# Scratch space for the squares of the final norm's first two quarters inside the expert round loop

A Trainium2 kernel in raw Bass, reviewed for correctness before it was run.

## The reference

~~~python
import math
import jax, jax.numpy as jnp
from jax import lax
import numpy as np
D_MODEL = 1024
BATCH = 1
SEQ = 256
DEPTH = 1
DEC_BATCH = 8
DEC_SEQ = 1
PAST_LEN = 2048
PAGE_SIZE = 128
D_CONV = D_MODEL
CONV_W = 3
N_RET_HEADS = 4
RET_DK = D_MODEL // N_RET_HEADS
RET_DV = 2 * RET_DK
RET_QK = N_RET_HEADS * RET_DK
RET_VDIM = N_RET_HEADS * RET_DV
RET_CHUNK = 128
ROPE_BASE = 10000.0
N_EXPERTS = 32
TOP_K = 4
D_FF = D_MODEL
SWIGLU_ALPHA = 1.702
SWIGLU_LIMIT = 7.0
EXPERT_BLOCK = 128
NORM_EPS = 1e-5
SPLIT_WIDTHS = (D_CONV, D_CONV, D_CONV, RET_QK, RET_QK, RET_VDIM, RET_VDIM, D_MODEL, D_MODEL)
N_IN_COLS = sum(SPLIT_WIDTHS)
kernel_name = "hybrid_conv_retention_moe_step"
def rmsnorm(x, g):
    x32 = x.astype(jnp.float32)
    y = x32 * lax.rsqrt(jnp.mean(x32 * x32, axis=-1, keepdims=True) + NORM_EPS)
    return (y * g.astype(jnp.float32)).astype(x.dtype)
def rotary(x, pos):
    half = x.shape[-1] // 2
    inv = ROPE_BASE ** (-jnp.linspace(0.0, 1.0, half, dtype=jnp.float32))
    ang = pos.astype(jnp.float32)[:, None] * inv[None, :]
    cos = jnp.cos(ang)[None, :, None, :]
    sin = jnp.sin(ang)[None, :, None, :]
    x32 = x.astype(jnp.float32)
    x1, x2 = x32[..., :half], x32[..., half:]
    return jnp.concatenate([x1 * cos - x2 * sin, x1 * sin + x2 * cos], axis=-1)
def retention_chunkwise(q, k, v, s0):
    B, L, H, DK = q.shape
    DV = v.shape[-1]
    C = math.gcd(L, RET_CHUNK)
    n = L // C
    log_g = jnp.log1p(-jnp.exp2(-5.0 - jnp.arange(H, dtype=jnp.float32)))
    pos = jnp.arange(C, dtype=jnp.float32)
    diff = pos[:, None] - pos[None, :]
    decay_mask = jnp.where(diff >= 0, jnp.exp(jnp.maximum(diff, 0.0)[None] * log_g[:, None, None]), 0.0)
    q_decay = jnp.exp((pos + 1.0)[None, :] * log_g[:, None])[..., None]
    k_decay = jnp.exp((C - 1.0 - pos)[None, :] * log_g[:, None])[..., None]
    chunk_decay = jnp.exp(C * log_g)[:, None, None]
    def to_chunks(t):
        return t.reshape(B, n, C, H, t.shape[-1]).transpose(1, 0, 3, 2, 4)
    qc, kc, vc = to_chunks(q), to_chunks(k), to_chunks(v.astype(jnp.float32))
    def step(S, inp):
        qb, kb, vb = inp
        scores = jnp.einsum('bhqd,bhkd->bhqk', qb, kb) * decay_mask
        intra = jnp.einsum('bhqk,bhkv->bhqv', scores, vb)
        cross = jnp.einsum('bhqd,bhdv->bhqv', qb * q_decay, S)
        S_new = chunk_decay * S + jnp.einsum('bhkd,bhkv->bhdv', kb * k_decay, vb)
        return S_new, intra + cross
    s_final, out = lax.scan(step, s0.astype(jnp.float32), (qc, kc, vc))
    out = out.transpose(1, 0, 3, 2, 4).reshape(B, L, H, DV)
    return out, s_final.astype(s0.dtype)
def short_conv(u, buf, w):
    L = u.shape[1]
    full = jnp.concatenate([buf.astype(u.dtype), u], axis=1)
    y = w[0] * full[:, 0:L]
    for i in range(1, CONV_W):
        y = y + w[i] * full[:, i:i + L]
    return y, full[:, -(CONV_W - 1):]
def mixer(xn, pos, conv_buf, ret_state, w_in, conv_w, w_a, w_b, w_o):
    B, L, _ = xn.shape
    proj = jnp.einsum('bld,dc->blc', xn, w_in)
    idx = [int(i) for i in np.cumsum(SPLIT_WIDTHS)[:-1]]
    cb, cc, ch, q, k, v, g, ga, gb = jnp.split(proj, idx, axis=-1)
    conv_out, conv_new = short_conv(cc * ch, conv_buf, conv_w)
    o_a = jnp.einsum('blc,cd->bld', cb * conv_out, w_a)
    qh = rotary(q.reshape(B, L, N_RET_HEADS, RET_DK), pos)
    kh = rotary(k.reshape(B, L, N_RET_HEADS, RET_DK), pos) * (RET_DK ** -0.5)
    vh = v.reshape(B, L, N_RET_HEADS, RET_DV)
    r, ret_new = retention_chunkwise(qh, kh, vh, ret_state)
    r = r * lax.rsqrt(jnp.mean(r * r, axis=-1, keepdims=True) + NORM_EPS)
    r = (jax.nn.silu(g.astype(jnp.float32)) * r.reshape(B, L, RET_VDIM)).astype(xn.dtype)
    o_b = jnp.einsum('blv,vd->bld', r, w_b)
    merged = jax.nn.sigmoid(ga) * o_a + jax.nn.sigmoid(gb) * o_b
    return jnp.einsum('bld,de->ble', merged, w_o), conv_new, ret_new
def expert_ffn(xb, w1, b1, w2, b2):
    h = xb @ w1 + b1
    gate, up = h[:, :D_FF], h[:, D_FF:]
    gate = jnp.minimum(gate, SWIGLU_LIMIT)
    up = jnp.clip(up, -SWIGLU_LIMIT, SWIGLU_LIMIT)
    glu = gate * jax.nn.sigmoid(SWIGLU_ALPHA * gate)
    return ((up + 1.0) * glu) @ w2 + b2
def moe_ffn(x, w_router, b_router, w_e1, b_e1, w_e2, b_e2):
    shp = x.shape
    xt = x.reshape(-1, D_MODEL)
    T = xt.shape[0]
    logits = xt.astype(jnp.float32) @ w_router.astype(jnp.float32) + b_router.astype(jnp.float32)
    top_vals, top_idx = lax.top_k(logits, TOP_K)
    gates = jax.nn.softmax(top_vals, axis=-1)
    TK = T * TOP_K
    flat_e = top_idx.reshape(TK)
    order = jnp.argsort(flat_e, stable=True)
    sorted_e = flat_e[order]
    counts = jnp.zeros((N_EXPERTS,), jnp.int32).at[flat_e].add(1)
    padded = (counts + EXPERT_BLOCK - 1) // EXPERT_BLOCK * EXPERT_BLOCK
    pad_end = jnp.cumsum(padded)
    pad_start = pad_end - padded
    start = jnp.cumsum(counts) - counts
    dest = pad_start[sorted_e] + jnp.arange(TK, dtype=jnp.int32) - start[sorted_e]
    n_blocks = -(-TK // EXPERT_BLOCK) + N_EXPERTS
    rows = n_blocks * EXPERT_BLOCK
    token_of = (order // TOP_K).astype(jnp.int32)
    row_token = jnp.zeros((rows,), jnp.int32).at[dest].set(token_of)
    block_expert = jnp.minimum(
        jnp.searchsorted(pad_end, jnp.arange(n_blocks, dtype=jnp.int32) * EXPERT_BLOCK, side='right'),
        N_EXPERTS - 1).astype(jnp.int32)
    xb = xt[row_token].reshape(n_blocks, EXPERT_BLOCK, D_MODEL)
    def run_block(args):
        blk, e = args
        return expert_ffn(blk, w_e1[e], b_e1[e], w_e2[e], b_e2[e])
    yb = lax.map(run_block, (xb, block_expert)).reshape(rows, D_MODEL)
    y_assign = yb[dest] * gates.reshape(TK)[order][:, None].astype(x.dtype)
    y = jnp.zeros((T, D_MODEL), x.dtype).at[token_of].add(y_assign.astype(x.dtype))
    return y.reshape(shp)
def layer(x, pos, conv_buf, ret_state, norm1, w_in, conv_w, w_a, w_b, w_o,
          norm2, w_router, b_router, w_e1, b_e1, w_e2, b_e2):
    m, conv_new, ret_new = mixer(rmsnorm(x, norm1), pos, conv_buf, ret_state, w_in, conv_w, w_a, w_b, w_o)
    h = x + m
    h = h + moe_ffn(rmsnorm(h, norm2), w_router, b_router, w_e1, b_e1, w_e2, b_e2)
    return h, conv_new, ret_new
def setup_inputs(seed: int = 0) -> dict:
    key = jax.random.key(seed)
    ks = jax.random.split(key, 20)
    f32 = jnp.float32
    nrm = lambda k, s, sc: jax.random.normal(k, s, f32) * sc
    return {
        "x_prompt": nrm(ks[0], (BATCH, SEQ, D_MODEL), 1.0),
        "x_sample": nrm(ks[1], (DEC_BATCH, DEC_SEQ, D_MODEL), 1.0),
        "state_conv": nrm(ks[2], (DEPTH, DEC_BATCH, CONV_W - 1, D_CONV), 0.5),
        "state_ret": nrm(ks[3], (DEPTH, DEC_BATCH, N_RET_HEADS, RET_DK, RET_DV), 0.1),
        "norm1": 1.0 + nrm(ks[4], (DEPTH, D_MODEL), 0.02),
        "w_in": nrm(ks[5], (DEPTH, D_MODEL, N_IN_COLS), D_MODEL ** -0.5),
        "conv_w": nrm(ks[6], (DEPTH, CONV_W, D_CONV), CONV_W ** -0.5),
        "w_a": nrm(ks[7], (DEPTH, D_CONV, D_MODEL), D_CONV ** -0.5),
        "w_b": nrm(ks[8], (DEPTH, RET_VDIM, D_MODEL), RET_VDIM ** -0.5),
        "w_o": nrm(ks[9], (DEPTH, D_MODEL, D_MODEL), D_MODEL ** -0.5),
        "norm2": 1.0 + nrm(ks[10], (DEPTH, D_MODEL), 0.02),
        "w_router": nrm(ks[11], (DEPTH, D_MODEL, N_EXPERTS), D_MODEL ** -0.5),
        "b_router": nrm(ks[12], (DEPTH, N_EXPERTS), 0.01),
        "w_e1": nrm(ks[13], (DEPTH, N_EXPERTS, D_MODEL, 2 * D_FF), D_MODEL ** -0.5),
        "b_e1": nrm(ks[14], (DEPTH, N_EXPERTS, 2 * D_FF), 0.02),
        "w_e2": nrm(ks[15], (DEPTH, N_EXPERTS, D_FF, D_MODEL), D_FF ** -0.5),
        "b_e2": nrm(ks[16], (DEPTH, N_EXPERTS, D_MODEL), 0.02),
        "norm_f": 1.0 + nrm(ks[17], (D_MODEL,), 0.02),
    }
def reference(x_prompt, x_sample, state_conv, state_ret, norm1, w_in, conv_w, w_a, w_b, w_o,
              norm2, w_router, b_router, w_e1, b_e1, w_e2, b_e2, norm_f):
    B, L = x_prompt.shape[0], x_prompt.shape[1]
    pos_p = jnp.arange(L, dtype=jnp.int32)
    pos_s = PAST_LEN + jnp.arange(x_sample.shape[1], dtype=jnp.int32)
    h_p, h_s = x_prompt, x_sample
    conv_p_l, ret_p_l, conv_s_l, ret_s_l = [], [], [], []
    for l in range(DEPTH):
        conv0 = jnp.zeros((B, CONV_W - 1, D_CONV), x_prompt.dtype)
        ret0 = jnp.zeros((B, N_RET_HEADS, RET_DK, RET_DV), state_ret.dtype)
        h_p, cp, rp = layer(h_p, pos_p, conv0, ret0, norm1[l], w_in[l], conv_w[l], w_a[l], w_b[l], w_o[l],
                            norm2[l], w_router[l], b_router[l], w_e1[l], b_e1[l], w_e2[l], b_e2[l])
        h_s, cs, rs = layer(h_s, pos_s, state_conv[l], state_ret[l], norm1[l], w_in[l], conv_w[l], w_a[l],
                            w_b[l], w_o[l], norm2[l], w_router[l], b_router[l], w_e1[l], b_e1[l], w_e2[l], b_e2[l])
        conv_p_l.append(cp); ret_p_l.append(rp); conv_s_l.append(cs); ret_s_l.append(rs)
    y_prompt = rmsnorm(h_p, norm_f)
    y_sample = rmsnorm(h_s, norm_f)
    conv_prompt = jnp.stack(conv_p_l)
    ret_prompt = jnp.stack(ret_p_l)
    conv_sample = jnp.stack(conv_s_l)
    ret_sample = jnp.stack(ret_s_l)
    return (y_prompt, y_sample, conv_prompt, ret_prompt, conv_sample, ret_sample)
_drawn_inputs = setup_inputs
def setup_inputs(seed=0):
    import zlib
    import numpy as np
    out = dict(_drawn_inputs(seed))
    spreads = {}
    factors = {'b_router': 2.813, 'b_e1': 5.501, 'b_e2': 6.277, 'norm_f': 2.87}
    for name, (base, spread) in spreads.items():
        noise = np.random.default_rng([zlib.crc32(name.encode()), seed]).standard_normal(out[name].shape)
        drawn = base * np.exp(spread * noise) if base else spread * noise
        out[name] = __import__('jax').numpy.asarray(drawn.astype(out[name].dtype))
    for name, factor in factors.items():
        out[name] = (out[name] * factor).astype(out[name].dtype)
    return out
~~~

## The kernel before

This version passed the check below.

Parts that the change does not touch are left out, as marked.

~~~python
import concourse.bass as bass
from concourse import mybir
from contextlib import ExitStack
import numpy as np
F32 = mybir.dt.float32
BF16 = mybir.dt.bfloat16
I32 = mybir.dt.int32
ALU = mybir.AluOpType
ACT = mybir.ActivationFunctionType
AX = mybir.AxisListType
D = 1024
LP = 256
NS = 8
T = LP + NS
TT = 3
ROWS = (128, 128, NS)
KD = D // 128
H = 4
DK = D // H
DV = 2 * DK
NV = DV // 128
PAST = 2048
E = 32
TOP = 4
SLOTS = 64
PAIRS = E // 2
MAX_ROUNDS = -(-T // SLOTS)
ALPHA = 1.702
LIMIT = 7.0
EPS = 1e-5
PRIMED = 1
ADDS = 5
ADD_BANKS = (3, 6, 7, 4, 2)
TURN_BANKS = (5, 3)
Y_BANKS = (4, 2)
ADD_TILES = ((0, 0), (0, 1), (1, 0), (1, 1))
TILE_ORDER = (2, 0, 1)
SPLITS = ((0, 2, 0, D), (0, 0, 0, D), (1, 2, 0, D), (1, 0, 0, D),
          (0, 1, 0, D // 2), (0, 1, D // 2, D), (1, 1, 0, D // 2), (1, 1, D // 2, D))
RANKED = 4096.0
RING = 12
CH = 2048
MIXER_CHUNKS = 5 * RING
# ... lines 44 to 46 left out
PAIR_CHUNKS = 2 * (W1_CHUNKS + W2_CHUNKS)
WIDE = W1_KS * 2 * D
SLOT_CHUNKS = WIDE // CH
RING_SLOTS = RING // SLOT_CHUNKS
WIDE_SLOTS = RING_SLOTS + 2
FIRST_ORDER = (0, 1, 2, 3, 6, 4, 5, 7, 8, 9, 10, 11)
COUNTED = PAIR_CHUNKS - 4
SPARE_PAIRS = 2
SPARE_PARTS = 5
QUARTERS = 4
QUARTER_BANKS = (2, 0, 1, 2)
C_ID = 0
C_TRI = C_ID + 128
C_KDEC = C_TRI + 128
C_SLOT = C_KDEC + 2 * H
C_THR = C_SLOT + SLOTS
C_PICK = C_THR + MAX_ROUNDS
C_COS = C_PICK + E + 2
C_SIN, C_COSK, C_SINK = C_COS + T, C_COS + 2 * T, C_COS + 3 * T
C_MASK = C_COS + 4 * T
N_CONST = C_MASK + H * LP
TABLE_PARTS = (0, C_COS, C_MASK, N_CONST)
W_CB, W_CC, W_CH, W_Q, W_K, W_V, W_G, W_GA, W_GB = (0, 1024, 2048, 3072, 4096, 5120, 7168, 9216, 10240)
# ... lines 70 to 136 left out
FILLING, ROUND_FILLINGS = round_of_fillings()
LOOP_FILLINGS = 2 * PAIR_CHUNKS // WIDE_SLOTS
# ... lines 139 to 164 left out
PROJ_BANKS = 3
RS_BANK, TURN_BANK, SUM_BANK = 3, 4, 5
DEFERRED = (2, 3)
STEP_EVERY = 6.2
SUMMED = 4
VALUES_TO_STEP = 18.0
CONV_ORDER = (("cc", 0), ("ch", 0), ("cc", 1), ("cb", 0), ("ch", 1))
# ... lines 172 to 251 left out
        elif what in ("out", "st"):
            use((what, which[0], 0), 6)
            use((what, which[0], 1), 7)
        elif what == "ct":
            use(event, TURN_BANK)
    use(("wo", 2, 0), 4)
    for t in range(2):
        for c in range(2):
            use(("wo", t, c), 2 * t + c)
    use(("hT", 2, 0), 0)
    for n, (t, g) in enumerate([(0, 0), (0, 1), (1, 0), (1, 1)]):
        use(("hT", t, g), 5 + n % 3)
    use("logits", 1)
    use("last_logits", 6)
    use("rank", 2)
    use("count", 1)
    for i, h in enumerate(DEFERRED):
        use(("st", h, 0), (0, 3)[i])
        use(("st", h, 1), (4, 2)[i])
    return plan, count
def build(nc, a, o):
    order = mixer_order()
    plan, uses = bank_plan(order)
    ctx = ExitStack()
    with ctx:
        def sb(name, shape, dt=F32):
            return ctx.enter_context(nc.sbuf_tensor(name, shape, dt))
        def sem(name):
            return ctx.enter_context(nc.semaphore(name))
        ring = sb("ring", [128, RING, CH])
        hx = sb("hx", [128, TT, D])
        cst = sb("cst", [128, N_CONST])
        par = sb("par", [128, KD, N_PAR])
        ones = sb("ones", [128, 128])
        stat = sb("stat", [128, 16])
        sums3 = sb("sums3", [128, 2, QUARTERS + 2])
        router = sb("router", [128, KD, E])
        router_b = sb("router_b", [128, E])
        rg = sb("rg", [128, 2, TT, E + 2])
        rgc = sb("rgc", [128, 2, TT, 2])
        rounds_i = sb("rounds_i", [128, 1], I32)
        hs = sb("hs", [128, D // 4])
        arena = sb("arena", [128, 21700])
        def view(at, *dims):
            n = int(np.prod(dims))
            assert at + n <= 21700
            v = arena[:, at:at + n]
            if len(dims) == 2:
                v = v.rearrange("p (a b) -> p a b", a=dims[0])
            if len(dims) == 3:
                v = v.rearrange("p (a b c) -> p a b c", a=dims[0], b=dims[1])
            return v
        xnT = view(0, KD, T)
        xsT = view(2112, KD, 32)
        rT = view(2368, H * NV, T)
        x_raw = view(2368, KD, T)
        x_gained = view(4480, KD, T)
        x_squares = view(10816, KD, T)
        cos_r, sin_r = view(15100, T), view(15364, T)
        sg = view(6592, 2, 4, T)
        qT = view(8704, 4, T)
        kT = view(9760, 4, T)
        rot = view(10816, 4, T)
        v_sb = view(11872, 2, DV)
        values = [v_sb, v_sb, v_sb, view(14000, 2, DV)]
        vs_sb = view(12896, 128)
        ktok = view(13024, 2, DK)
        sc = view(13536, 384)
        st = view(14000, 2, DV)
        sq = view(15100, NV, T)
        rinv = view(16160, T)
        rq = hx[:, 0:2, :].rearrange("p a (b v) -> p (a b) v", b=2)
        one_col = view(21576, 63)
        qv = view(21640, 2, 2 * NS)
        ks = view(17448, 2, 2 * NS)
        S = [view(17480 + 1024 * n, 2, DV) for n in range(3)]
        vb = [view(20552 + 512 * n, DV) for n in range(2)]
        cc = view(8704, 4, T)
        U = view(9760, 4, T + 2)
        cv = view(10824, 4, T)
        aT = view(11880, KD, T)
        ctok = view(14000, D)
        merged = view(6592, KD, T)
        gas = merged
        gbs = view(8704, KD, T)
        xn2 = [view(0, D), cst[:, C_COS:C_COS + D], view(1024, D)]
        hT = view(8704, KD, T)
        ws = view(0, D)
        route = view(14400, 20, E)
        squares2 = [view(10816, D), view(10816 + 3 * D // 2, D), view(18144, D)]
        xp = view(10816, 3 * 2 * D // 2).bitcast(BF16).rearrange("p (t n d) -> p t n d", n=3, t=2)
        spare = [hx[:, 2, :], view(15072, D), cst[:, C_COS + D:C_COS + 2 * D]]
        spare_low, spare_high = view(17120, 512), view(19168, 512)
        v_kept = [view(15072, 2, DV), view(16096, 2, DV)]
        k_kept = [view(17120, 2, DK), view(17632, 2, DK)]
        st_kept = [view(18144, 2, DV), cst[:, C_COS:C_COS + D].rearrange("p (k v) -> p k v", k=2)]
        xps = view(13888, D // 2).bitcast(BF16)
        P = view(2048, TT * 2 * SLOTS // 2).bitcast(BF16).rearrange("p (t s) -> p t s", s=SLOTS)
        Pg = view(14400, TT * 2, SLOTS)
        pick = view(2240, SLOTS).bitcast(BF16).rearrange("p (e s) -> p e s", e=2)
        xgT = view(0, KD, 128)
        gcl = view(1024, 512)
        ucl = view(1536, 512)
        sig = view(17632, 512)
        acts = ucl
        squares3 = view(10816, 5, 256)
        y_gained = view(16096, D // 2)
        actT = view(16096, 2, 512)
        ysb = view(18144, D)
        pgT = view(21344, LP + 32)
        n2b = cst[:, C_COS + D:C_COS + 2 * D]
        b2 = view(17148, D)
        b1 = view(18172, 2 * D)
        bp = view(20320, D).bitcast(BF16)
        P32 = view(10560, 2, SLOTS)
        bp2 = view(19808, D // 2).bitcast(BF16)
        bias_rest = view(10816, 2 * D)
        bias_part = view(12864, D).bitcast(BF16)
        wide_slots = [ring[:, 2 * SLOT_CHUNKS * n:2 * SLOT_CHUNKS * (n + 1), :].rearrange("p a n -> p (a n)")
                      for n in range(RING_SLOTS // 2)] + [view(2368, 2 * WIDE)]
        slots = [wide_slots[n // 2][:, WIDE * (n % 2):WIDE * (n % 2 + 1)] for n in range(WIDE_SLOTS)]
        same_row, nfs, nfb = slots[0][:, 0:128], slots[0][:, 128:384], slots[0][:, 384:384 + D]
        tri_b = sb("tri_b", [128, 128], BF16)
        ones_b = sb("ones_b", [128, 128], BF16)
        sel_b = sb("sel_b", [128, TT, E], BF16)
        rs_t = sb("rs_t", [128, 128])
        sample_part = view(10816 + 3 * D // 2, 3 * D // 2).bitcast(BF16).rearrange("p (n d) -> p n d", n=3)
        psum = [ctx.enter_context(nc.psum_tensor(f"bank{n}", [128, 512], F32)) for n in range(8)]
        cos, sin = cst[:, C_COS:C_COS + T], cst[:, C_SIN:C_SIN + T]
        cosk, sink = cst[:, C_COSK:C_COSK + T], cst[:, C_SINK:C_SINK + T]
        ident = cst[:, C_ID:C_ID + 128]
        tri = cst[:, C_TRI:C_TRI + 128]
        slot_no = cst[:, C_SLOT:C_SLOT + SLOTS]
        def mask(h, n):
            return cst[:, C_MASK + h * LP:C_MASK + h * LP + n]
        v_kept_dram = nc.dram_tensor("v_kept", (len(DEFERRED), 128, 2, DV), F32, kind="Internal").ap()
        k_kept_dram = nc.dram_tensor("k_kept", (len(DEFERRED), 128, 2, DK), F32, kind="Internal").ap()
        v_dram = nc.dram_tensor("v_decode", (H, NS, DV), F32, kind="Internal").ap()
        chunk = [sem(f"chunk{n}") for n in range(RING)]
        slot_in = [chunk[SLOT_CHUNKS * n] for n in range(RING_SLOTS)] + [sem("rT_slot_in"), sem("merged_slot_in")]
        slot_base = [MIXER_CHUNKS // RING] * RING_SLOTS + [0, 0]
        chunk_used = sem("chunk_used")
        piece = [[chunk[SLOT_CHUNKS * ((W2_FS - 1) * c + n) + 1] for n in range(W2_FS - 1)] for c in range(W2_CHUNKS)] \
            + [[sem(f"piece{c}_{n}") for n in range(W2_FS - 1)] for c in range(W2_CHUNKS)]
        piece_base = [MIXER_CHUNKS // RING] * W2_CHUNKS + [0] * W2_CHUNKS
        quarter_done, quarter_combined, quarter_added = sem("quarter_done"), sem("quarter_combined"), sem("quarter_added")
        quarter_lo, quarter_hi, quarter_squared = sem("quarter_lo"), sem("quarter_hi"), sem("quarter_squared")
        filled = [sem(f"filled{n}") for n in range(8)]
        emptied = [sem(f"emptied{n}") for n in range(8)]
        x_in = [sem(f"x_in{t}") for t in range(TT)]
        cst_in = [sem(f"cst_in{n}") for n in range(3)]
        par_in, router_in, router_ready, row0_out = sem("par_in"), sem("router_in"), sem("router_ready"), sem("row0_out")
        const_set = sem("const_set")
        raw_in = [sem(f"raw_in{n}") for n in range(2)]
        first_w = [[sem(f"first_w{j}_{n}") for n in range(2)] for j in range(3)]
        x_squared, x_summed, xg_ready, xn_ready = sem("x_squared"), sem("x_summed"), sem("xg_ready"), sem("xn_ready")
        xsT_ready = sem("xsT_ready")
        dve = sem("dve")
        qk_ready = sem("qk_ready")
        vs_out = [sem("vs_out0"), sem("vs_out1")]
        gate_sig, st_out = sem("gate_sig"), sem("st_out")
        qs_ready = sem("qs_ready")
        S_in = [sem(f"S_in{n}") for n in range(3)]
        S_out = [sem(f"S_out{n}") for n in range(3)]
        vb_in = [sem(f"vb_in{n}") for n in range(2)]
        S_scaled, S_new, S_read = sem("S_scaled"), sem("S_new"), sem("S_read")
        rq_half, rq_ready, rq_used = sem("rq_half"), sem("rq_ready"), sem("rq_used")
        sq_ready, sq_half, sq_sum = sem("sq_ready"), sem("sq_half"), sem("sq_sum")
        rT_ready, ctok_out, merged_ready = sem("rT_ready"), sem("ctok_out"), sem("merged_ready")
        saved, kept_in, kept_read = sem("saved"), sem("kept_in"), sem("kept_read")
        kept_out = sem("kept_out")
        spare_in = sem("spare_in")
        prepared = sem("prepared")
        late_in = sem("late_in")
        sumsq2, mean2, root2 = sem("sumsq2"), sem("mean2"), sem("root2")
        part_ready, rest_ready, parts_zero = sem("part_ready"), sem("rest_ready"), sem("parts_zero")
        h_decode, xps_ready = sem("h_decode"), sem("xps_ready")
        xn2_ready, below_max, gate_exp = sem("xn2_ready"), sem("below_max"), sem("gate_exp")
        selected, routed, rounds_ready = sem("selected"), sem("routed"), sem("rounds_ready")
        first_hot = sem("first_hot")
        cols_ready, pick_ready, pick_read, P_ready = sem("cols_ready"), sem("pick_ready"), sem("pick_read"), sem("P_ready")
        gathered, xg_lo, xg_hi = sem("gathered"), sem("xg_lo"), sem("xg_hi")
        pg_turned, pgT_ready = sem("pg_turned"), sem("pgT_ready")
        up_done, g_clip, u_clip, sig_ready, ug_ready, act_ready = (sem("up_done"), sem("g_clip"), sem("u_clip"),
                                                                   sem("sig_ready"), sem("ug_ready"), sem("act_ready"))
        act_turned, actT_ready, down_done = sem("act_turned"), sem("actT_ready"), sem("down_done")
        y_ready, y_hi_ready = sem("y_ready"), sem("y_hi_ready")
        combined, added, round_done = sem("combined"), sem("added"), sem("round_done")
        hs_zero, hs_ready, tail_in, pad_zero = sem("hs_zero"), sem("hs_ready"), sem("tail_in"), sem("pad_zero")
        hs_squared, hs_summed, hs_root, hs_inv, hs_out = (sem("hs_squared"), sem("hs_summed"), sem("hs_root"), sem("hs_inv"),
                                                          sem("hs_out"))
        mean3, root3, inv3 = sem("mean3"), sem("root3"), sem("inv3")
        gained, y_scaled, y_last, y_out = sem("gained"), sem("y_scaled"), sem("y_last"), sem("y_out")
        block = ctx.enter_context(nc.Block())
        def fill(pe, name):
            bank, n = plan[name]
            if n > 1:
                pe.wait_ge(emptied[bank], n - 1)
            return psum[bank]
        def fills(ins, name):
            ins.then_inc(filled[plan[name][0]], 1)
        def read(eng, name):
            bank, n = plan[name]
            eng.wait_ge(filled[bank], n)
            return psum[bank]
        def empties(ins, name):
            ins.then_inc(emptied[plan[name][0]], 1)
        def was_read(eng, name):
            bank, n = plan[name]
            eng.wait_ge(emptied[bank], n)
        def was_filled(eng, name):
            bank, n = plan[name]
            eng.wait_ge(filled[bank], n)
        by_quarter = hx[:, 0:2, :].rearrange("p t (c q n) -> p t c q n", c=2, q=QUARTERS)
        def quarter_is_done(eng, r, it, q):
            if q % 2 == 0:
                eng.wait_ge(quarter_done, 2 * r + q // 2 + 1)
            elif q == 1:
                eng.wait_ge(chunk_used, COUNTED * it + COUNTED)
            else:
                eng.wait_ge(down_done, 2 * it + 2)
        def bank_of_quarter(t, q):
            return psum[((6, 7), (4, 5))[t][q % 2]][:, 0:256]
        def bank_of_logits(t):
            return "last_logits" if t == 1 else "logits"
        w_mixer, w_pairs = a["w_mixer"], a["w_pairs"]
        @block.sync
        def _(sp):
            def load_tables(n):
                c = slice(TABLE_PARTS[n], TABLE_PARTS[n + 1])
                sp.dma_start(cst[:, c], a["tables"][:, c]).then_inc(cst_in[n], 16)
            mixer = [last for *_, last in mixer_parts()]
# ... lines 484 to 521 left out
            def load_spare(pair, parts):
                src = w_pairs[pair, PAIR_CHUNKS // 2 - 1][:, WIDE:2 * WIDE]
                for part in parts:
                    if part < len(spare):
                        dst, c = spare[part], slice(D * part, D * (part + 1))
                    else:
                        at = D * len(spare) + 512 * (part - len(spare))
                        dst, c = (spare_low, spare_high)[part - len(spare)], slice(at, at + 512)
                    sp.dma_start(dst, src[:, c]).then_inc(spare_in, 16)
            def load_pair(it, pair, number, fresh=False):
                def is_free(n):
# ... lines 533 to 550 left out
                for n in FIRST_ORDER if number == 0 else range(PAIR_CHUNKS):
# ... lines 552 to 560 left out
                    at = slot_of(number, n)
                    dst = slots[at]
                    if number == PAIRS - 1 and n >= PAIR_CHUNKS - 2 * W2_CHUNKS:
                        is_free(n)
                        mine_in = piece[n - (PAIR_CHUNKS - 2 * W2_CHUNKS)]
                        for f in range(W2_FS):
                            sp.dma_start(dst[:, D * f:D * (f + 1)], mine[:, D * f:D * (f + 1)])\
                                .then_inc(mine_in[f] if f < W2_FS - 1 else slot_in[at], 16)
                    elif not is_wide(number):
# ... lines 570 to 576 left out
                        is_free(n)
                        sp.dma_start(dst, mine).then_inc(slot_in[at], 16)
                        if number == 0 and fresh and n == 4:
                            was_filled(sp, ("hT", 2, 0))
# ... lines 581 to 618 left out
        def _(pool):
# ... lines 620 to 681 left out
            def rest(i):
# ... lines 683 to 686 left out
                if part == 0:
                    src, dst = xn2[t][0:n, lo:hi], xn2[t][0:n, lo:hi]
                else:
                    src, dst = xn2[t][0:n, lo:hi], xp[:, t, 2, lo:hi] if t < 2 else sample_part[0:n, 2, :]
                    pool.wait_ge(rest_ready, SPLITS.index((0, t, lo, hi)) + 1)
                pool.tensor_tensor(dst, src, is_part, ALU.subtract).then_inc(rest_ready, 1)
            for i in range(4):
                rest(i)
# ... lines 695 to 719 left out
        def _(ac):
# ... lines 721 to 730 left out
            for event in order:
# ... lines 732 to 800 left out
                    was_read(ac, ("rsT", h))
                    for g in range(2):
                        was_read(ac, ("out", h, g))
                    if h >= 1:
                        was_filled(ac, ("ss", h - 1))
                    ac.activation(sq[:, :, :], rT[:, NV * h:NV * (h + 1), :], ACT.Square).then_inc(sq_ready, 1)
                elif what == "ss":
                    bank = read(ac, event)
                    if h >= 1:
                        ac.wait_ge(rT_ready, h)
                    empties(ac.activation(rinv[:, :], bank[:, 0:T], ACT.Sqrt, scale=1.0 / DV, bias=stat[:, 15:16]), event)
                elif what == "ct":
                    bank = read(ac, event)
                    if h == 0:
                        was_filled(ac, ("out", H - 1, 1))
                        ac.wait_ge(saved, 32 * len(DEFERRED))
                    empties(ac.activation(ctok[0:NS + 2, 512 * h:512 * (h + 1)], bank[0:NS + 2, :], ACT.Copy), event)
                    if h == 1:
                        for g in range(2):
                            was_read(ac, ("ct", g))
                        ac.dma_start(o["conv_prompt"][0, 0], ctok[0:2, :]).then_inc(ctok_out, 16)
                        ac.dma_start(o["conv_sample"][0, :, 1, :], ctok[2:2 + NS, :]).then_inc(ctok_out, 16)
                elif what == "proj":
                    (name, g), j = which
                    if name == "g":
                        bank = read(ac, event)
                        if j == 0 and g >= 2:
                            ac.wait_ge(rT_ready, g - 1)
                        ac.activation(sg[:, g % 2, j, :], bank[:, 0:T], ACT.Sigmoid).then_inc(gate_sig, 1)
                    elif name == "cc":
                        bank = read(ac, event)
                        if g == 1:
                            was_read(ac, ("proj", ("ch", 0), j))
                        empties(ac.activation(cc[:, j, :], bank[:, 0:T], ACT.Copy), event)
                    elif name in ("ga", "gb"):
                        bank = read(ac, event)
                        if name == "ga" and j == 0:
                            ac.wait_ge(rT_ready, H - 1 + g)
                        if (name, g, j) == ("gb", 0, 0):
                            was_filled(ac, ("proj", ("wa", 1), 3))
                        dst = (gas if name == "ga" else gbs)[:, 4 * g + j, :]
                        empties(ac.activation(dst, bank[:, 0:T], ACT.Sigmoid), event)
            def norm2(t):
                n = ROWS[t]
                ac.activation(squares2[t][0:n, :], hx[0:n, t, :], ACT.Square, accum_out=stat[0:n, t:t + 1]).then_inc(sumsq2, 1)
                ac.wait_ge(mean2, TILE_ORDER.index(t) + 1)
                ac.activation(stat[:, 6 + t:7 + t], stat[:, 3 + t:4 + t], ACT.Sqrt).then_inc(root2, 1)
            def split(part, t, lo=0, hi=D):
                n = ROWS[t]
                if part == 0:
                    ac.wait_ge(xn2_ready, TILE_ORDER.index(t) + 1 + (1 if lo else 0))
                else:
                    ac.wait_ge(rest_ready, SPLITS.index((0, t, lo, hi)) + 1)
                dst = xp[:, t, part, lo:hi] if t < 2 else sample_part[0:n, part, :]
                ac.activation(dst, xn2[t][0:n, lo:hi], ACT.Copy).then_inc(part_ready, 1)
            use = ("wo", 2, 0)
            bank = read(ac, use)
            for j in range(4):
                ins = ac.activation(ws[0:NS, 256 * j:256 * (j + 1)], bank[32 * j:32 * j + NS, 0:256], ACT.Copy)
            empties(ins, use)
            ac.wait_ge(h_decode, 1)
            norm2(2)
            ac.wait_ge(hs_zero, 1)
            for j in range(4):
                ac.activation(hs[32 * j:32 * j + NS, :], hx[0:NS, 2, 256 * j:256 * (j + 1)], ACT.Copy).then_inc(hs_ready, 1)
            for c in range(2):
                was_read(ac, ("wo", 0, c))
            norm2(0)
            ac.wait_ge(parts_zero, 1)
            split(0, 2)
            split(0, 0)
            bank = read(ac, ("hT", 0, 1))
            empties(ac.activation(hT[:, 4:8, 0:128], bank[:, :].rearrange("p (k q) -> p k q", k=4), ACT.Copy), ("hT", 0, 1))
            split(1, 2)
            split(1, 0)
            ac.wait_ge(rest_ready, SPLITS.index((1, 2, 0, D)) + 1)
            ac.wait_ge(part_ready, SPLITS.index((1, 2, 0, D)) + 1)
            for part in range(3):
                ac.activation(xps[32 * part:32 * part + NS, :], sample_part[0:NS, part, :], ACT.Copy).then_inc(xps_ready, 1)
            for c in range(2):
                was_read(ac, ("wo", 1, c))
            ac.wait_ge(xps_ready, 3)
            norm2(1)
            split(0, 1, 0, D // 2)
            split(0, 1, D // 2, D)
            def low_half(g):
                ac.wait_ge(gathered, 2 * g + (1 + PRIMED))
                ac.activation(xgT[:, 0:4, :], psum[6][:, :].rearrange("p (k s) -> p k s", k=4), ACT.Copy).then_inc(xg_lo, 1)
            def state_half(i, g):
                ac.activation(st_kept[i][:, g, :], read(ac, ("st", DEFERRED[i], g))[:, :], ACT.Copy).then_inc(kept_read, 1)
            ac.wait_ge(xn2_ready, 4)
            state_half(0, 0)
            state_half(0, 1)
            low_half(0)
            ac.wait_ge(below_max, 1)
            ac.activation(route[:, 3:6, :], route[:, 3:6, :], ACT.Exp).then_inc(gate_exp, 1)
            split(1, 1, 0, D // 2)
            split(1, 1, D // 2, D)
            ac.wait_ge(rest_ready, len(SPLITS))
            state_half(1, 0)
            state_half(1, 1)
            ac.wait_ge(rounds_ready, 1)
            rounds = ac.value_load(rounds_i[0:1, 0:1], min_val=1, max_val=MAX_ROUNDS)
            ac.wait_ge(kept_out, 16)
            def square(t, q):
                ac.activation(squares3[:, 2 * (q % 2) + t, :].rearrange("p (c n) -> p c n", c=2), by_quarter[:, t, :, q, :],
                              ACT.Square, accum_out=sums3[:, t, q:q + 1]).then_inc(quarter_squared, 1)
            with ac.Fori(0, rounds) as r:
                def expert_pair(pair, last=False):
                    it = r * PAIRS + pair
                    ac.wait_ge(pg_turned, it + (1 + PRIMED))
                    ac.wait_ge(pad_zero, 1)
                    ac.activation(pgT[:, 0:T], psum[TURN_BANKS[0]][:, 0:T], ACT.Copy).then_inc(pgT_ready, 1)
                    for e in range(2):
                        ac.wait_ge(g_clip, 2 * it + e + 1)
                        ac.activation(sig, gcl, ACT.Sigmoid, scale=ALPHA).then_inc(sig_ready, 1)
                        if e == 0:
                            low_half(it + 1)
                        elif last:
                            ac.activation(stat[:, 13:14], stat[:, 12:13], ACT.Sqrt)
                        ac.wait_ge(act_turned, 2 * it + e + 1)
                        ac.activation(actT[:, e, :], psum[TURN_BANKS[e]][:, :], ACT.Copy).then_inc(actT_ready, 1)
                    for e in range(1 if last else 2):
                        ac.wait_ge(down_done, 2 * it + e + 1)
                        ac.activation(ysb[SLOTS * e:SLOTS * (e + 1), 512:1024], psum[Y_BANKS[e]][64:128, :], ACT.Copy)\
                            .then_inc(y_hi_ready, 1)
                    if not last:
                        return
                    for q in range(QUARTERS):
                        quarter_is_done(ac, r, it, q)
                        ac.activation(ysb[64:128, 512 + 128 * q:512 + 128 * (q + 1)], psum[QUARTER_BANKS[q]][64:128, 128 * q:128 * (q + 1)],
                                      ACT.Copy).then_inc(quarter_hi if q < QUARTERS - 1 else y_hi_ready, 1)
                        if q in (1, 2):
                            for t in range(2):
                                ac.wait_ge(quarter_added, 4 * r + 2 * (q - 1) + t + 1)
                                square(t, q - 1)
                with ac.Fori(0, PAIRS - 1) as pair:
                    expert_pair(pair)
                expert_pair(PAIRS - 1, last=True)
            for t in range(2):
                ac.wait_ge(added, ADDS * PAIRS * rounds + t + 1)
                square(t, 2)
            ac.wait_ge(added, ADDS * PAIRS * rounds + 3)
            ac.activation(squares3[:, 4, :], hs[:, :], ACT.Square, accum_out=stat[:, 4:5]).then_inc(hs_squared, 1)
            for t in range(2):
                ac.wait_ge(added, ADDS * PAIRS * rounds + t + 4)
                square(t, 3)
                ac.wait_ge(mean3, 1)
                ac.wait_ge(quarter_squared, 4 * rounds + 2 + t + 1)
                ac.activation(stat[:, 8 + t:9 + t], sums3[:, t, 3:4], ACT.Sqrt, scale=1.0 / D,
                              bias=sums3[:, t, 5:6]).then_inc(root3, 1)
                if t == 0:
                    ac.wait_ge(hs_summed, 1)
                    ac.activation(stat[:, 7:8], psum[3][:, 0:1], ACT.Sqrt, scale=1.0 / D, bias=stat[:, 15:16]).then_inc(hs_root, 1)
            ac.wait_ge(inv3, 2)
            ac.wait_ge(gained, 1)
            ac.activation(y_gained, y_gained, ACT.Copy, scale=stat[:, 11:12]).then_inc(y_last, 1)
            ac.wait_ge(y_last, 1)
            ac.dma_start(o["y_prompt"][0, 128:256, 512:D], y_gained).then_inc(y_out, 16)
            ac.wait_ge(row0_out, 16)
            ac.wait_ge(st_out, 16 * (H - len(DEFERRED)))
        @block.vector
        def _(v):
            steps = [0]
            for primed in (P_ready, xg_hi):
                v.sem_inc(primed, PRIMED)
            v.sem_inc(added, ADDS)
            def own(ins):
                steps[0] += 1
                ins.then_inc(dve, 1)
            def settle():
                v.wait_ge(dve, steps[0])
            def prepare_experts():
                v.wait_ge(router_in, 32)
                v.tensor_tensor(router[:, :, :], router[:, :, :], par[:, :, R_NORM2:R_NORM2 + 1].to_broadcast([128, KD, E]),
                                ALU.mult).then_inc(router_ready, 1)
                v.wait_ge(late_in, 48)
                was_filled(v, ("proj", ("wa", 1), 3))
                v.wait_ge(ctok_out, 32)
                for bias, parts, n in ((b1, bp, 2 * D), (b2, bp2, D)):
                    own(v.memset(parts[3 * E:128, :], 0.0))
                    src = bias[0:E, :]
                    for part in range(3):
                        own(v.tensor_copy(bias_part[0:E, 0:n], src))
                        settle()
                        if part < 2:
                            own(v.tensor_tensor(bias_rest[0:E, 0:n], src, bias_part[0:E, 0:n], ALU.subtract))
                        own(v.tensor_copy(parts[E * part:E * (part + 1), :], bias_part[0:E, 0:n]))
                        settle()
                        src = bias_rest[0:E, 0:n]
                v.sem_inc(prepared, 1)
            def mean_to(src, dst, out_sem):
                v.tensor_scalar(dst, src, 1.0 / D, EPS, ALU.mult, ALU.add).then_inc(out_sem, 1)
            v.wait_ge(const_set, 7)
            own(v.memset(stat[:, 15:16], EPS))
            v.wait_ge(par_in, 16)
            for k in range(KD):
                if k % 4 == 0:
                    v.wait_ge(raw_in[k // 4], 16)
                v.tensor_scalar(x_gained[:, k, :], x_raw[:, k, :], par[:, k, R_NORM:R_NORM + 1], None, ALU.mult).then_inc(xg_ready, 1)
            v.wait_ge(x_squared, 2)
            own(v.tensor_tensor(x_squares[:, 0:4, :], x_squares[:, 0:4, :], x_squares[:, 4:8, :], ALU.add))
            settle()
            own(v.tensor_tensor(x_squares[:, 0:2, :], x_squares[:, 0:2, :], x_squares[:, 2:4, :], ALU.add))
            settle()
            v.tensor_tensor(x_squares[:, 0, :], x_squares[:, 0, :], x_squares[:, 1, :], ALU.add).then_inc(x_summed, 1)
            was_read(v, "x_sums")
            own(v.reciprocal(rinv[:, :], rinv[:, :]))
            settle()
            v.wait_ge(cst_in[1], 16)
            own(v.tensor_tensor(cos_r, cos, rinv[:, :], ALU.mult))
# ... lines 1012 to 1019 left out
            def rotate(event):
                _, (name, g), j = event
                dst, cs, sn = (qT, cos, sin) if name == "q" else (kT, cosk, sink)
                if (name, g) == ("q", 0):
                    cs, sn = cos_r, sin_r
# ... lines 1025 to 1032 left out
                was_read(v, hi)
                v.tensor_tensor(dst[:, j - 1, :], rot[:, 0, :], rot[:, 1, :], ALU.subtract).then_inc(qk_ready, 1)
                v.tensor_tensor(dst[:, j, :], rot[:, 2, :], rot[:, 3, :], ALU.add).then_inc(qk_ready, 1)
                qk[0] += 2
                v.wait_ge(qk_ready, qk[0])
            qk = [0]
            for event in order:
# ... lines 1040 to 1057 left out
                elif what == "step" and which[0] % NS == NS - 1:
                    h = which[0] // NS
                    empties(v.tensor_copy(rs_t[:, :], read(v, ("rs", h))[:, 0:128]), ("rs", h))
                elif what == "rsT":
                    h = which[0]
# ... lines 1063 to 1249 left out
            def first_pair(n, t):
                return rg[:, n, t, 0:2].rearrange("p (e o) -> p e o", o=1).to_broadcast([128, 2, SLOTS])
            def hot(dst, t):
                return v.tensor_tensor(dst, slot_no.rearrange("p (o s) -> p o s", o=1).to_broadcast([128, 2, SLOTS]),
                                       first_pair(0, t), ALU.is_equal)
            hot(P[:, 0:2, :], 0).then_inc(first_hot, 1)
# ... lines 1256 to 1342 left out
            def add_quarter(r, it, q):
                for t in range(2):
                    if q < 2:
                        v.wait_ge(quarter_combined, 4 * r + 2 * q + t + 1)
                    else:
                        v.wait_ge(combined, ADDS * it + (1 if q == 2 else 4) + t)
                    v.tensor_tensor(by_quarter[:, t, :, q, :], by_quarter[:, t, :, q, :],
                                    bank_of_quarter(t, q).rearrange("p (c n) -> p c n", c=2),
                                    ALU.add).then_inc(quarter_added if q < 2 else added, 1)
# ... lines 1352 to 1385 left out
        def _(pe):
# ... lines 1387 to 1428 left out
            for event in order:
# ... lines 1430 to 1515 left out
                elif what == "rsT":
                    h = which[0]
                    bank = fill(pe, event)
                    was_read(pe, ("rs", h))
                    fills(pe.transpose(bank[:, 0:128], rs_t[:, :], ident), event)
                elif what == "ss":
                    h = which[0]
# ... lines 1523 to 1814 left out
INPUTS = ["x_prompt", "x_sample", "state_conv", "state_ret", "norm2",
          "w_router", "b_router", "b_e1", "b_e2", "norm_f"]
OUTPUTS = [("y_prompt", (1, LP, D)), ("y_sample", (NS, 1, D)), ("conv_prompt", (1, 1, 2, D)),
           ("ret_prompt", (1, 1, H, DK, DV)), ("conv_sample", (1, NS, 2, D)), ("ret_sample", (1, NS, H, DK, DV))]
def kernel(**inputs):
# ... lines 1820 to 1829 left out
    a = {n: nc.dram_tensor(f"in_{n}", x.shape, F32, kind="ExternalInput").ap() for n, x in arrays.items()}
    o = {n: nc.dram_tensor(f"out_{n}", s, F32, kind="ExternalOutput").ap() for n, s in OUTPUTS}
# ... lines 1832 to 1835 left out
~~~

## The change

The final norm's sums of squares are taken quarter by quarter, and quarters 0 and 1 are squared on ScalarE inside the round loop. The elementwise squares are thrown away, since only `accum_out` into `sums3` is used. The change sends the discarded squares of quarters 0 and 1 to four 128-word regions that hold nothing live in the loop, viewed as 256 bf16 elements each. `squares3`, which shares its space with the gather source `xp`, is then written only after the last round, so `xp` stays whole for every round.

~~~diff
--- before.py
+++ after.py
@@ -353,9 +353,8 @@
         gcl = view(1024, 512)
         ucl = view(1536, 512)
         sig = view(17632, 512)
         acts = ucl
-        squares3 = view(10816, 5, 256)
         y_gained = view(16096, D // 2)
         actT = view(16096, 2, 512)
         ysb = view(18144, D)
         pgT = view(21344, LP + 32)
@@ -370,12 +369,14 @@
         wide_slots = [ring[:, 2 * SLOT_CHUNKS * n:2 * SLOT_CHUNKS * (n + 1), :].rearrange("p a n -> p (a n)")
                       for n in range(RING_SLOTS // 2)] + [view(2368, 2 * WIDE)]
         slots = [wide_slots[n // 2][:, WIDE * (n % 2):WIDE * (n % 2 + 1)] for n in range(WIDE_SLOTS)]
         same_row, nfs, nfb = slots[0][:, 0:128], slots[0][:, 128:384], slots[0][:, 384:384 + D]
+        squares3 = view(10816, 5, 256)
         tri_b = sb("tri_b", [128, 128], BF16)
         ones_b = sb("ones_b", [128, 128], BF16)
         sel_b = sb("sel_b", [128, TT, E], BF16)
         rs_t = sb("rs_t", [128, 128])
+        unused_squares = [part.bitcast(BF16) for part in (view(14784, 128), view(14912, 128), view(19680, 128), rs_t[:, :])]
         sample_part = view(10816 + 3 * D // 2, 3 * D // 2).bitcast(BF16).rearrange("p (n d) -> p n d", n=3)
         psum = [ctx.enter_context(nc.psum_tensor(f"bank{n}", [128, 512], F32)) for n in range(8)]
         cos, sin = cst[:, C_COS:C_COS + T], cst[:, C_SIN:C_SIN + T]
         cosk, sink = cst[:, C_COSK:C_COSK + T], cst[:, C_SINK:C_SINK + T]
@@ -902,9 +903,10 @@
             ac.wait_ge(rounds_ready, 1)
             rounds = ac.value_load(rounds_i[0:1, 0:1], min_val=1, max_val=MAX_ROUNDS)
             ac.wait_ge(kept_out, 16)
             def square(t, q):
-                ac.activation(squares3[:, 2 * (q % 2) + t, :].rearrange("p (c n) -> p c n", c=2), by_quarter[:, t, :, q, :],
+                dst = unused_squares[2 * q + t] if q < 2 else squares3[:, 2 * (q - 2) + t, :]
+                ac.activation(dst.rearrange("p (c n) -> p c n", c=2), by_quarter[:, t, :, q, :],
                               ACT.Square, accum_out=sums3[:, t, q:q + 1]).then_inc(quarter_squared, 1)
             with ac.Fori(0, rounds) as r:
                 def expert_pair(pair, last=False):
                     it = r * PAIRS + pair
~~~

## The check

The check is the build for the chip, then a run in the instruction-level simulator with its race detector on. The run must end, and the outputs must be finite and agree with the reference within bounds. The ways it can end:

A. it passes
B. a data race: two accesses to the same memory (SBUF, PSUM or DRAM) that nothing orders, a PSUM bank conflict among them
C. a semaphore race: a wait that different increments can meet, or an increment or clear that is not ordered with a wait and can change what the wait sees
D. deadlock or hang: instructions wait on each other for ever, whether the build finds the cycle, the simulator stops, or the run times out
E. NaN or inf turns up in an output or on the way
F. wrong values: finite, but they differ from the reference by more than the check allows
G. a read of memory that was never written or still holds another tile's data, or an access out of bounds
H. the build refuses the kernel: no space, an operand or instruction that the hardware rules do not allow, or a check of the builder such as low-precision accumulation
I. the chip stops the program with an error

## The review, before the run

**What moves.** `square(t, q)` keeps its input, its `accum_out=sums3[:, t, q:q + 1]` and its `quarter_squared` increment. Only the destination changes, and only for q < 2. No semaphore count or wait differs, so a new deadlock or semaphore race has no source in the edit. For q = 2 and 3, `2 * (q - 2) + t` gives 0 to 3, the same indices as `2 * (q % 2) + t` gave. The definition of `squares3` moves a few lines but keeps its address.

**Shapes and build.** `view(at, 128).bitcast(BF16)` is [128, 256], as is `rs_t[:, :]` bitcast. The rearrange with c=2 gives [128, 2, 128], matching `by_quarter[:, t, :, q, :]`. `2 * q + t` runs over 0..3 for a list of four. `rs_t` is created before the list. ScalarE already writes bf16 from fp32 in `split`. `accum_out` stays fp32, so a low-precision check should not apply.

**Arena overlap, with numbers.**
- `Pg` is 14400..14784, and the next loop buffer is `spare[1]` at 15072. The views 14784..14912 and 14912..15040 lie between them.
- `spare_high` ends at 19680 and `bp2` starts at 19808. The third view fills that gap exactly.
- The wide slot is 2368..10560 and `ysb` ends at 19168. `actT`, `sig`, `bp` and `pgT` are all clear.
- No region overlaps another, and each is a whole number of words.

**Earlier owners of 14784..15040.** These words are rows 12..19 of `route`, and before that `st`, `values[3]` and `ctok`. ScalarE waits `saved`, and VectorE waits `ctok_out` in `prepare_experts`. The routing on VectorE finishes before its in-loop `g_clip`, which ScalarE awaits before any square. If `route` rows 12 and up were read again each round, only a second round would suffer. `rg` and `rgc` carry the ranks and gates in the loop.

**Earlier owners of 19680..19808.** These are `S[2]` (19528..20552) and `b1` (18172..20220). Loading `b1` over `S[2]` must already follow that buffer's store. VectorE then waits `late_in` and reads `b1` before the loop. Partitions 32..127 were last touched by `S[2]` traffic, which the same chain covers. The wait in the `b1` load is not visible, so this is the place that deserves the least trust.

**`rs_t`.** VectorE writes it and TensorE transposes it for `("rsT", h)`. ScalarE passes `was_read(ac, ("rsT", h))` for every head before squaring that head, long before the loop. No later use is visible.

**`xp` against the squares after the loop.** `squares3` (10816..12096) still overlaps `xp` (10816..13888), and TensorE still runs the primed gather for a next round. The first overlapping write is now `square(t, 2)`, behind `ac.wait_ge(added, ADDS * PAIRS * rounds + t + 1)`. That is later than the old first write, so this hazard only shrinks.

**Rounds.** The mean is 264·4/32 = 33 tokens per expert, with a spread near 5.4. A maximum above 64 is very unlikely, so one round runs. With more rounds the old code would have overwritten `xp`, and the new code does not. ScalarE would rewrite its own scratch a round later, just as it rewrites `sums3`.

**Numerics.** The Trainium skill, "ScalarE activation tables", says the accumulator adds the fp32 results, so bf16 rounding of the discarded output does not reach the sum. Even if rounded values were summed, the error over 512 elements would be about 1e-4 of that sum, and less after the root. Nothing reads the bf16 data, so uninitialised reads are not in play, and `square` keeps its input, so the edit brings in no new NaN.

Chances: A 90%, B 4%, C 0.5%, D 0.5%, E 0.5%, F 1.5%, G 0.5%, H 2%, I 0.5%.

Forecast: A

## The result

The version passed the check. It also gave the right result on a Trainium2 chip.

## An earlier try

An earlier version of this change failed with a data race:

~~~text
RaceCondition: Single-core race (core 0)
WRITE(arena) without proper synchronization with prior op WRITE(arena) which is Activation instruction #337, but this WRITE is only synchronized with Activation instructions through #335.
Prior Instruction I-1742 : ACT Activation wait:S[quarter_added]>=R[Activation_tmp_1739] out=[dt.float32@arena_set+14784:[[21700, 128], [1, 256]], dt.float32@sums3_set:[[12, 128], [1, 1]]] in=[dt.float32@hx_set:[[3072, 128], [512, 2], [1, 128]], 0, 1, 0] func=ActivationFunctionType.Square  update:S[quarter_squared]++1
Current Instruction I-1746 : ACT Activation wait:S[quarter_added]>=R[Activation_tmp_1743] out=[dt.float32@arena_set+14784:[[21700, 128], [1, 256]], dt.float32@sums3_set+6:[[12, 128], [1, 1]]] in=[dt.float32@hx_set+1024:[[3072, 128], [512, 2], [1, 128]], 0, 1, 0] func=ActivationFunctionType.Square  update:S[quarter_squared]++1
~~~

From that version to this one:

~~~diff
--- before.py
+++ after.py
@@ -348,39 +348,40 @@
         xps = view(13888, D // 2).bitcast(BF16)
         P = view(2048, TT * 2 * SLOTS // 2).bitcast(BF16).rearrange("p (t s) -> p t s", s=SLOTS)
         Pg = view(14400, TT * 2, SLOTS)
         pick = view(2240, SLOTS).bitcast(BF16).rearrange("p (e s) -> p e s", e=2)
         xgT = view(0, KD, 128)
         gcl = view(1024, 512)
         ucl = view(1536, 512)
         sig = view(17632, 512)
         acts = ucl
-        squares3 = view(14784, 256)
         y_gained = view(16096, D // 2)
         actT = view(16096, 2, 512)
         ysb = view(18144, D)
         pgT = view(21344, LP + 32)
         n2b = cst[:, C_COS + D:C_COS + 2 * D]
         b2 = view(17148, D)
         b1 = view(18172, 2 * D)
         bp = view(20320, D).bitcast(BF16)
         P32 = view(10560, 2, SLOTS)
         bp2 = view(19808, D // 2).bitcast(BF16)
         bias_rest = view(10816, 2 * D)
         bias_part = view(12864, D).bitcast(BF16)
         wide_slots = [ring[:, 2 * SLOT_CHUNKS * n:2 * SLOT_CHUNKS * (n + 1), :].rearrange("p a n -> p (a n)")
                       for n in range(RING_SLOTS // 2)] + [view(2368, 2 * WIDE)]
         slots = [wide_slots[n // 2][:, WIDE * (n % 2):WIDE * (n % 2 + 1)] for n in range(WIDE_SLOTS)]
         same_row, nfs, nfb = slots[0][:, 0:128], slots[0][:, 128:384], slots[0][:, 384:384 + D]
+        squares3 = view(10816, 5, 256)
         tri_b = sb("tri_b", [128, 128], BF16)
         ones_b = sb("ones_b", [128, 128], BF16)
         sel_b = sb("sel_b", [128, TT, E], BF16)
         rs_t = sb("rs_t", [128, 128])
+        unused_squares = [part.bitcast(BF16) for part in (view(14784, 128), view(14912, 128), view(19680, 128), rs_t[:, :])]
         sample_part = view(10816 + 3 * D // 2, 3 * D // 2).bitcast(BF16).rearrange("p (n d) -> p n d", n=3)
         psum = [ctx.enter_context(nc.psum_tensor(f"bank{n}", [128, 512], F32)) for n in range(8)]
         cos, sin = cst[:, C_COS:C_COS + T], cst[:, C_SIN:C_SIN + T]
         cosk, sink = cst[:, C_COSK:C_COSK + T], cst[:, C_SINK:C_SINK + T]
         ident = cst[:, C_ID:C_ID + 128]
         tri = cst[:, C_TRI:C_TRI + 128]
         slot_no = cst[:, C_SLOT:C_SLOT + SLOTS]
         def mask(h, n):
             return cst[:, C_MASK + h * LP:C_MASK + h * LP + n]
@@ -897,19 +898,20 @@
             split(1, 1, 0, D // 2)
             split(1, 1, D // 2, D)
             ac.wait_ge(rest_ready, len(SPLITS))
             state_half(1, 0)
             state_half(1, 1)
             ac.wait_ge(rounds_ready, 1)
             rounds = ac.value_load(rounds_i[0:1, 0:1], min_val=1, max_val=MAX_ROUNDS)
             ac.wait_ge(kept_out, 16)
             def square(t, q):
-                ac.activation(squares3.rearrange("p (c n) -> p c n", c=2), by_quarter[:, t, :, q, :],
+                dst = unused_squares[2 * q + t] if q < 2 else squares3[:, 2 * (q - 2) + t, :]
+                ac.activation(dst.rearrange("p (c n) -> p c n", c=2), by_quarter[:, t, :, q, :],
                               ACT.Square, accum_out=sums3[:, t, q:q + 1]).then_inc(quarter_squared, 1)
             with ac.Fori(0, rounds) as r:
                 def expert_pair(pair, last=False):
                     it = r * PAIRS + pair
                     ac.wait_ge(pg_turned, it + (1 + PRIMED))
                     ac.wait_ge(pad_zero, 1)
                     ac.activation(pgT[:, 0:T], psum[TURN_BANKS[0]][:, 0:T], ACT.Copy).then_inc(pgT_ready, 1)
                     for e in range(2):
                         ac.wait_ge(g_clip, 2 * it + e + 1)
@@ -935,19 +937,19 @@
                                 ac.wait_ge(quarter_added, 4 * r + 2 * (q - 1) + t + 1)
                                 square(t, q - 1)
                 with ac.Fori(0, PAIRS - 1) as pair:
                     expert_pair(pair)
                 expert_pair(PAIRS - 1, last=True)
             for t in range(2):
                 ac.wait_ge(added, ADDS * PAIRS * rounds + t + 1)
                 square(t, 2)
             ac.wait_ge(added, ADDS * PAIRS * rounds + 3)
-            ac.activation(squares3, hs[:, :], ACT.Square, accum_out=stat[:, 4:5]).then_inc(hs_squared, 1)
+            ac.activation(squares3[:, 4, :], hs[:, :], ACT.Square, accum_out=stat[:, 4:5]).then_inc(hs_squared, 1)
             for t in range(2):
                 ac.wait_ge(added, ADDS * PAIRS * rounds + t + 4)
                 square(t, 3)
                 ac.wait_ge(mean3, 1)
                 ac.wait_ge(quarter_squared, 4 * rounds + 2 + t + 1)
                 ac.activation(stat[:, 8 + t:9 + t], sums3[:, t, 3:4], ACT.Sqrt, scale=1.0 / D,
                               bias=sums3[:, t, 5:6]).then_inc(root3, 1)
                 if t == 0:
                     ac.wait_ge(hs_summed, 1)
~~~

## Which parts matter

Each of these was run through the same check:

- the change without its part at lines 357 to 357 (from `squares3 = view(10816, 5, 256)`) of the kernel before: passed the check

## Why

**Consecutive squares on one engine.** This is the place where the earlier try failed. There every `square` wrote one region, `squares3 = view(14784, 256)`. The report names two Activation instructions with output `arena_set+14784`. The first reads `hx` at offset 0 and sums into `sums3` at 0. The second reads `hx` at 1024 and sums into `sums3` at 6. Since `sums3` has six columns per tile, these are `square(0, 0)` and `square(1, 0)`.

The second is ordered only with Activation instructions through #335, while the first is #337. The wait on `quarter_added` concerns VectorE's add of a quarter. It says nothing about the ScalarE square issued just before.

The passing version adds no wait. It gives each write its own place:
- In a round, `unused_squares[2 * q + t]` takes indices 0 to 3.
- After the loop, `squares3[:, 2 * (q - 2) + t, :]` takes rows 0 to 3, and `hs` uses row 4.

No two squares within a round, and none after the loop, share a destination. Two of them sharing one with no chain of waits between them would bring back the kind of pair the report shows. The kernel before did reuse rows 0 to 3 after the loop for quarters 2 and 3, behind the `added` waits, and passed.

**Fitting the gaps.** A square has 256 elements. As bf16 that is 128 words, so the arena views cover 14784..14912, 14912..15040 and 19680..19808. They lie after `Pg` (ends 14784), before `spare[1]` (starts 15072), and between `spare_high` (ends 19680) and `bp2` (starts 19808). In fp32 the third would reach 19936 and overwrite part of `bp2`, which holds the split second bias. That variant was not run.

**`rs_t`.** ScalarE passes `was_read(ac, ("rsT", h))` in the mixer, so the transposed bank has been read, and TensorE has therefore finished with `rs_t`, before any square of the final norm. No use in the round loop is printed.

**`xp`.** `squares3` covers 10816..12096, the front of `xp` at 10816..13888. The kernel before wrote its rows 0 to 3 inside each round, over tile 0's first two split parts. Now the first square written there is `square(t, 2)` after the loop, behind `ac.wait_ge(added, ADDS * PAIRS * rounds + t + 1)`. `added` starts at `ADDS`, so this is VectorE's add of quarter 2 in the last pair of the last round. ScalarE has also passed `low_half(it + 1)` by then. The TensorE gather lines are left out, so the rest of that order rests on the clean race check.

**Values.** Only `accum_out=sums3[:, t, q:q + 1]` is read. The Trainium skill's "ScalarE activation tables" says the accumulator adds fp32 results, so the narrow discarded output need not affect the norm. The pass agrees within the bounds.

**The part left out.** Keeping the old definition of `squares3` also passed. The later line rebinds the name to the same address, so deleting the first one is tidying.

**Not settled.** No run prints the number of rounds. With two rounds the kernel before would have gathered from overwritten `xp`. That it passed suggests one round, but this is inference. Reuse of the four scratch regions by a second round is therefore not shown to have been exercised. The loads into the former `b1` and `S[2]` space are left out too.

## On a chip

The result states that this version also gave the right output on a Trainium2 chip, so what stays open is inputs that need more than one round, which no run shown is known to cover. That the bf16 destination leaves the sum in fp32 rests on the skill page "ScalarE activation tables"; the matching outputs agree with it but, by the review's estimate of about 1e-4, may not tell it from a sum of rounded squares.

## The review in hindsight

The forecast was right. The steps that decided it were the address arithmetic, such as "The third view fills that gap exactly", and the remark that `squares3` is now first written behind the first `added` waits after the loop.

There is one gap. The review asked who else owns each region, but hardly asked whether the squares collide with each other. It settled reuse with "ScalarE would rewrite its own scratch a round later, just as it rewrites `sums3`". The same instruction writes both, so the comparison is sound, but it names no wait that orders either. The earlier try shows the detector refusing two ScalarE writes to one place within one round. The distinct indices `2 * q + t` close that case. The review counted them against the length of the list and found that no region overlaps another, but did not say that this is what keeps the squares apart. For a later round it should have looked for a chain of waits that brings ScalarE back behind its earlier square. The lines for such a chain are partly left out.

## What to carry to other kernels

A discarded output is still a write: two ScalarE instructions that throw results into the same scratch need an order between them or separate places. When scratch moves, list every write to it, check that their destinations are distinct between synchronisation points, and then check the neighbours in words at the dtype actually used. A wait on another engine's semaphore covers the waiting engine's own earlier instructions only as far as the other engine had itself waited for them, directly or through a chain of waits, when it issued the increment, which may stop short of the one just issued.
